# A change to a kernel

A Trainium2 kernel in Tile. Each change is traced through the code before it is run; then its result is given, and at the end why.

## The inputs

From the reference program:

~~~python
D_MODEL = 1024
BATCH = 1
SEQ = 512
DEPTH = 1
D_RNN = D_MODEL // 2
N_RNN_BLOCKS = 8
RNN_BLOCK = D_RNN // N_RNN_BLOCKS
CONV_WIDTH = 4
CONV_LEFT = 2
LRU_C = 8.0
N_ATTN_HEADS = 8
HEAD_DIM = 64
D_ATTN = N_ATTN_HEADS * HEAD_DIM
DILATED_PATTERNS = ((128, 1), (512, 4), (2048, 16))
Q_BLOCK = 128
N_BUCKETS = 32
MAX_DISTANCE = 1024
D_MIX = D_RNN + D_ATTN
D_IN = 2 * D_RNN + 3 * D_ATTN
D_FF = 4 * D_MODEL
EPS = 1e-6
NEG_INF = -1e30
kernel_name = "hybrid_rglru_dilated_attn_block"
_drawn_inputs = setup_inputs
def setup_inputs(seed: int = 0) -> dict:
    key = jax.random.key(seed)
    ks = jax.random.split(key, 24)
    f32 = jnp.float32
    def nrm(k, shape, s):
        return jax.random.normal(k, shape, f32) * s
    def gain(k, shape):
        return 1.0 + 0.02 * jax.random.normal(k, shape, f32)
    def lam(k):
        u = jax.random.uniform(k, (DEPTH, D_RNN), f32, minval=0.9, maxval=0.999)
        s = u ** (1.0 / LRU_C)
        return jnp.log(s) - jnp.log1p(-s)
    return {
        "x": jax.random.normal(ks[0], (BATCH, SEQ, D_MODEL), f32),
        "attn_norm_g": gain(ks[1], (DEPTH, D_MODEL)),
        "w_in": nrm(ks[2], (DEPTH, D_MODEL, D_IN), D_MODEL ** -0.5),
        "conv_w": nrm(ks[3], (DEPTH, CONV_WIDTH, D_RNN), CONV_WIDTH ** -0.5),
        "conv_b": nrm(ks[4], (DEPTH, D_RNN), 0.01),
        "lru_wa_fwd": nrm(ks[5], (DEPTH, N_RNN_BLOCKS, RNN_BLOCK, RNN_BLOCK), RNN_BLOCK ** -0.5),
        "lru_ba_fwd": nrm(ks[6], (DEPTH, D_RNN), 0.01),
        "lru_wx_fwd": nrm(ks[7], (DEPTH, N_RNN_BLOCKS, RNN_BLOCK, RNN_BLOCK), RNN_BLOCK ** -0.5),
        "lru_bx_fwd": nrm(ks[8], (DEPTH, D_RNN), 0.01),
        "lru_lam_fwd": lam(ks[9]),
        "lru_wa_bwd": nrm(ks[10], (DEPTH, N_RNN_BLOCKS, RNN_BLOCK, RNN_BLOCK), RNN_BLOCK ** -0.5),
        "lru_ba_bwd": nrm(ks[11], (DEPTH, D_RNN), 0.01),
        "lru_wx_bwd": nrm(ks[12], (DEPTH, N_RNN_BLOCKS, RNN_BLOCK, RNN_BLOCK), RNN_BLOCK ** -0.5),
        "lru_bx_bwd": nrm(ks[13], (DEPTH, D_RNN), 0.01),
        "lru_lam_bwd": lam(ks[14]),
        "rel_bias": nrm(ks[15], (N_BUCKETS, N_ATTN_HEADS), 0.5),
        "norm_rnn_g": gain(ks[16], (DEPTH, D_RNN)),
        "norm_attn_g": gain(ks[17], (DEPTH, D_ATTN)),
        "w_out": nrm(ks[18], (DEPTH, D_MIX, D_MODEL), D_MIX ** -0.5),
        "mlp_norm_g": gain(ks[19], (DEPTH, D_MODEL)),
        "w_up": nrm(ks[20], (DEPTH, D_MODEL, D_FF), D_MODEL ** -0.5),
        "w_down": nrm(ks[21], (DEPTH, D_FF, D_MODEL), D_FF ** -0.5),
        "final_norm_g": gain(ks[22], (D_MODEL,)),
    }
def setup_inputs(seed=0):
    import zlib
    import numpy as np
    out = dict(_drawn_inputs(seed))
    spreads = {}
    factors = {'lru_ba_fwd': 41.056,
     'lru_bx_fwd': 31.713,
     'lru_ba_bwd': 41.651,
     'lru_bx_bwd': 30.773,
     'norm_rnn_g': 74.933,
     'norm_attn_g': 79.315,
     'mlp_norm_g': 14.172,
     'final_norm_g': 22.615}
    for name, (base, spread) in spreads.items():
        noise = np.random.default_rng([zlib.crc32(name.encode()), seed]).standard_normal(out[name].shape)
        drawn = base * np.exp(spread * noise) if base else spread * noise
        out[name] = __import__('jax').numpy.asarray(drawn.astype(out[name].dtype))
    for name, factor in factors.items():
        out[name] = (out[name] * factor).astype(out[name].dtype)
    return out
~~~

## The kernel

This version passes the check below. Parts that the changes do not touch are left out, as marked.

~~~python
import math
from collections import deque
from contextlib import ExitStack
import numpy as np
import concourse.bass as bass
import concourse.tile as tile
from concourse import mybir
from concourse._compat import with_exitstack
from concourse.masks import make_identity
FT = mybir.dt.float32
FR = mybir.dt.float32r
AF = mybir.ActivationFunctionType
OP = mybir.AluOpType
P = 128
S = 512
D = 1024
KD = D // P
NH = 8
DH = 64
NBUCK = 32
# ... lines 21 to 29 left out
HF = NF // 2
NQ = HF // 4
# ... lines 32 to 48 left out
OSEQ = ("11", "21", "s2", "s3", "s4", "s1", "22")
RSEQ = ("11", "s2", "s3", "s4", "s1", "21", "22")
# ... lines 51 to 56 left out
NW = 3 * P
CW = 2 * P
def bias_onehot():
# ... lines 60 to 64 left out
        half = window // (2 * dil)
# ... lines 66 to 74 left out
    oh = np.zeros((NBUCK + 1, NW + CW), np.float32)
    oh[NBUCK, :] = NEG
    idx = np.arange(rel.size)
    keep = (m > 0) & ((np.abs(rel) <= NEAR) == (idx < NW))
    oh[bucket[keep], idx[keep]] = 1.0
    oh[NBUCK, idx[keep]] = np.log(m[keep].astype(np.float64)).astype(np.float32)
    return bias_rows(oh)
# ... lines 82 to 85 left out
def hybrid_kernel(ctx: ExitStack, tc, xw, xn, w_in, w_v, w_out, w_up, w_dn, gates, vecs, rel, onehot, fg, out):
    nc = tc.nc
    consts = ctx.enter_context(tc.tile_pool(name="consts", bufs=1))
    big = ctx.enter_context(tc.tile_pool(name="big", bufs=1))
    stream = ctx.enter_context(tc.tile_pool(name="stream", bufs=3))
    work = ctx.enter_context(tc.tile_pool(name="work", bufs=1))
    dram = ctx.enter_context(tc.tile_pool(name="dram", bufs=1, space=bass.MemoryType.DRAM))
    psum = ctx.enter_context(tc.tile_pool(name="psum", bufs=1, space=bass.MemoryType.PSUM))
# ... lines 94 to 97 left out
    def g_(name, dt=FT, shape=(P, S)):
        return work.tile(list(shape), dt, name=name, tag="g", bufs=NG)
    def small(name, w):
        return work.tile([P, w], FT, name=name, tag="sm%d" % w, bufs=8)
    def ps_(name, tag):
        return psum.tile([P, S], FT, name=name, tag=tag, bufs={"pj": 4, "gs": 2, "et": 2}[tag])
# ... lines 104 to 119 left out
    pwarm = ps_("pwarm", "et")
# ... lines 121 to 123 left out
        ts, tt = nc.gpsimd.tensor_scalar, nc.gpsimd.tensor_tensor
# ... lines 125 to 135 left out
        tt(z, z, e8, op=OP.mult)
        tt(z2, z, z, op=OP.mult)
# ... lines 138 to 143 left out
        tt(pl, pl, z, op=OP.mult)
        ts(pl, pl, 2.0, None, op0=OP.mult)
        tt(sp, pl, sp, op=OP.add)
# ... lines 147 to 163 left out
    cu, cq, cd_ = {}, {}, []
    for h in range(2):
# ... lines 166 to 172 left out
        cd_.append(len(chunks))
        for a, b in (("11", "s1"), ("s2", "22"), ("s3", "21")):
            for q in range(NQ):
                chunks.extend([(h, a, q), (h, b, q)])
        chunks.extend([(h, "s4", q) for q in range(NQ)])
    C_V, C_G, C_QK, C_WO, C_WA = 4, 8, 12, 20, 27
    raws, splits = {}, {}
# ... lines 180 to 182 left out
    def source(c):
# ... lines 184 to 187 left out
        return ublock(*c[:3]) if len(c) == 4 else wblock(*c)
    def oblock(b, half=1):
        return w_out[int(half), int(b[1]) - 1, int(b[0]) - 1]
    def wblock(h, b, q):
        return w_dn[h, int(b[1]) - 1, (int(b[0]) - 1) * NQ + q]
    plain = deque(i for i, c in enumerate(chunks) if c is not None and not (isinstance(c, tuple) and c[1][0] in "st"))
    def emit_dma():
        if plain:
            i = plain.popleft()
            r = stream.tile([P, 1024], FT, name="wraw", tag="wraw", bufs=3)
            nc.sync.dma_start(r, source(chunks[i]))
            raws[i] = r
    held, swap = {}, {}
    ON_DVE = (7, 8, 9)
    BY_DMA = [C_WA + OSEQ.index(w) for w in ("s2", "s3", "s4")]
    for (h, f0, kind), i in cq.items():
        if kind == "11" and (h, f0) != (0, 4):
            swap[i], swap[i + 1] = i + 1, i
    negs = {}
    def conv_neg(i, lo):
        act(lo, raws[i], AF.Copy, scale=-1.0)
        nc.gpsimd.dma_start(lo, raws[i], accum_op=OP.add)
# ... lines 210 to 221 stand in the diff
            if i in ON_DVE:
                nc.vector.tensor_copy(hi, raws[i])
            else:
                act(hi, raws[i], AF.Copy)
    def conv_lo(i):
        if i < len(chunks):
            i = swap.get(i, i)
            r = raws.pop(i)
            if i not in BY_DMA:
                lo = stream.tile([P, 1024], FR, name="wlo", tag="wlo", bufs=4)
                nc.vector.tensor_tensor(lo, r, f(splits[i][0]), op=OP.subtract)
                splits[i] += (lo,)
            c = chunks[i]
            if isinstance(c, tuple) and c[0] in ("o", "r"):
                if c[1][0] != "s":
                    emit_dma()
                elif c == ("r", "s2"):
                    nc.gpsimd.dma_start(r, oblock("21", 0), accum_op=OP.add)
                    raws[C_WO + RSEQ.index("s4")] = r
            elif isinstance(c, tuple) and len(c) == 4:
                h, kind, f0 = c[:3]
                if kind == "t1" and cq[h, f0, "t2"] not in raws:
                    nc.gpsimd.dma_start(r, ublock(h, "22", f0), accum_op=OP.add)
                    raws[cq[h, f0, "t2"]] = r
                elif kind == "22":
                    t = raws[cq[h, f0, "t3"]]
                    nc.vector.tensor_tensor(t, t, r, op=OP.add)
                elif kind in ("t2", "21"):
                    held[kind] = r
                    if len(held) == 2:
                        t = held.pop("t2")
                        nc.vector.tensor_tensor(t, t, held.pop("21"), op=OP.add)
                        raws[cq[h, f0, "t4"]] = t
                        emit_dma()
                if kind in ("11", "22"):
                    emit_dma()
# ... lines 258 to 265 stand in the diff
        if k == 2:
            conv_hi(c + 3)
        elif k == 4:
            conv_lo(c + 3)
    def feed_q(c, k):
        if k == 1:
            conv_hi(c + 3)
        elif k == 5:
            conv_lo(c + 3)
    def mm3(o, a, b, first, last, on=False):
        nc.tensor.matmul(o, lhsT=a[0], rhs=b[0], start=bool(first), stop=False, skip_group_check=on)
        nc.tensor.matmul(o, lhsT=a[0], rhs=b[1], start=False, stop=False, skip_group_check=on)
        nc.tensor.matmul(o, lhsT=a[1], rhs=b[0], start=False, stop=bool(last), skip_group_check=on)
    gwr = {}
    def gate_load(t):
        gwr[t] = g_("gwr", shape=(P, 4 * DH))
        nc.sync.dma_start(gwr[t], gates[t])
    h_hi = big.tile([P, KD, S], FR, name="h_hi", tag="bigA")
    h_lo = big.tile([P, KD, S], FR, name="h_lo", tag="bigB")
    XW = S + 3 * P
    xwt, w3 = [], []
    for k in range(KD):
        if 4 <= k < 7:
            xwt.append(stream.tile([P, 1024], FT, name="wraw", tag="wraw", bufs=3)[:, :XW])
        else:
            xwt.append(work.tile([P, 1024], FT, name="tw", tag="tw", bufs=4)[:, :XW])
        if k < 2:
            nc.sync.dma_start(xwt[k][:, :S], xw[k][:, :S])
            nc.sync.dma_start(xwt[k][:, S:], xw[k][:, S:])
        else:
            nc.sync.dma_start(xwt[k], xw[k])
    sqx = {}
    def cvx(k):
        x, w = xwt[k][:, :S], xwt[k][:, S:]
        act(h_hi[:, k, :], x, AF.Copy, scale=vec("ag", k))
        hi, lo = g_("w3h", FR), g_("w3l", FR)
        if k == 0:
            nc.vector.tensor_copy(hi[:, :3 * P], w)
        else:
            act(hi[:, :3 * P], w, AF.Copy)
        stt(h_lo[:, k, :], x, vec("ag", k), f(h_hi)[:, k, :], op0=OP.mult, op1=OP.subtract)
        nc.vector.tensor_tensor(lo[:, :3 * P], w, f(hi)[:, :3 * P], op=OP.subtract)
        w3.append((hi, lo))
    def sq(k):
# ... lines 310 to 316 stand in the diff
    next(spc)
    for k in range(1, KD):
        cvx(k)
        sq(k)
        if k >= 2:
            addsq(k - 1)
    emit_dma()
    for t in range(4):
        gate_load(t)
    emit_dma()
    addsq(7)
    emit_dma()
    def hk(k):
        return (h_hi[:, k, :], h_lo[:, k, :])
    def wk(c, k):
        if c < 3:
            return tuple(t[:, c * P:(c + 1) * P] for t in w3[k])
        hi, lo = splits[c]
        return (hi[:, k * P:(k + 1) * P], lo[:, k * P:(k + 1) * P])
    def fan(t, c, n, w):
        base = t[:, c:c + 1]
        return bass.AP(tensor=base.tensor, offset=base.offset, ap=[base.ap[0]] + ([[1, n]] if n > 1 else []) + [[0, w]])
    def rows_of(cols, tag):
        pr = ps_("prow", tag)
        for tt in range(4):
            nc.tensor.transpose(pr[:, tt * P:(tt + 1) * P], cols(tt), ident)
        return pr
# ... lines 344 to 350 left out
    def row_tile(cols, tag):
        pr = rows_of(lambda tt: fan(cols, tt, 1, P), tag)
        r = g_("rrow")
        act(r, pr, AF.Copy)
# ... lines 355 to 357 left out
        for tt in range(4):
            nc.tensor.matmul(pc[:, tt:tt + 1], lhsT=ss[:, tt * P:(tt + 1) * P], rhs=ones[:, 0:1], start=True, stop=True)
        return pc[:, 0:4]
    pxr = {t: ps_("pxr", "pj") for t in range(3)}
    for k in range(KD):
        if k == KD - 1:
            rcol = rstd_cols(col_sums(sqx[0], "et"), D)
# ... lines 365 to 369 left out
        for t in range(3):
            mm3(pxr[t], wk(t, k), hk(k), False, k == KD - 1)
    relt = consts.tile([NB3, P], FT, name="relt")
    BCOL = (slice(0, NW), slice(NW, NW + CW))
    oht = [work.tile([NB3, S], FT, name="oht", tag="g", bufs=NG)[:, :n] for n in (NW, CW)]
    nbd = dram.tile([NH, NW + CW], FT, name="nbd")
    ohr = []
    relr = consts.tile([NB3, P], FR, name="relr")
    def bias_round(i):
# ... lines 379 to 382 left out
        t = work.tile([NB3, S], FR, name="ohr", tag="g", bufs=NG)[:, :(NW, CW)[i]]
# ... lines 384 to 387 left out
    def bias_prep():
        for i in range(2):
            n = (NW, CW)[i]
            pbz = ps_("pbias", "pj")
# ... lines 392 to 412 left out
    def conv_b(t):
        xr, c = xrt.pop(t), xc[t]
# ... lines 415 to 424 left out
    def lru_gates(t):
        pg = [ps_("pg", "pj") for _ in range(4)]
# ... lines 427 to 434 left out
    def lru_x(t):
        for m, x in ((1, xc[t]), (3, xcs.pop(t))):
# ... lines 437 to 452 left out
    def scan_ops(t):
        hs = []
        def one(d):
            def pre():
                r, ix, a = gact[t, 2 * d], gact.pop((t, 2 * d + 1)), lru_a[t, d]
# ... lines 458 to 460 left out
            def run():
                r, ix, a = gact.pop((t, 2 * d)), hs.pop(), lru_a.pop((t, d))
# ... lines 463 to 470 left out
        def pre1():
            keep = hs.pop()
# ... lines 473 to 481 left out
    def scan_ops_end(t):
        def both():
            hs, g = scanned.pop(t), gt.pop(t)
# ... lines 485 to 496 left out
        if half in ssy:
# ... lines 498 to 503 left out
    def rnn_cols():
        rc[0] = rstd_cols(col_sums(ssy[0], "et"), S)
        rc[2] = consts.tile([P, 4], FT, name="nrc0")
        nc.vector.tensor_scalar(rc[2], rc[0], -1.0, None, op0=OP.mult)
    def proj_thunks(c, tag, done):
        o = {}
        def mk(k):
            def run():
                if k == 0:
                    o["p"] = ps_("pp", tag)
                mm3(o["p"], wk(c, k), hk(k), k == 0, k == KD - 1)
                feed(c, k)
                if k == KD - 1:
                    done(o["p"])
            return run
        return [mk(k) for k in range(KD)]
# ... lines 520 to 528 left out
    pxr[3] = ps_("pxr", "pj")
    def xmm(ks):
        for k in ks:
            mm3(pxr[3], wk(3, k), hk(k), k == 0, k == KD - 1)
    for i in (3, 4, 5):
        conv_hi(i)
    for i in (3, 4, 5):
        conv_lo(i)
    xmm((0,))
    rstd = row_tile(rcol, "et")
# ... lines 539 to 566 left out
    vtag = {0: "et", 2: "gs", 3: "gs", 1: "et"}
    steps = [(k, tt) for k in range(KD) for tt in (0, 2, 3, 1)]
    for n, (k, tt) in enumerate(steps):
# ... lines 570 to 572 left out
        hi, lo = splits[c]
        sl = slice((k % 2) * S, (k % 2 + 1) * S)
        tsl = slice(tt * P, (tt + 1) * P)
        mm3(pv[tt], (h_hi[:, k, tsl], h_lo[:, k, tsl]), (hi[:, sl], lo[:, sl]), k == 0, k == KD - 1)
# ... lines 577 to 582 left out
        if n == 6:
            conv_b(3)
            conv_lo(6)
        if n == 7:
            conv_hi(7)
            conv_lo(7)
        if n in (7, 9):
            bias_round((n - 7) // 2)
        if n == 12:
            conv_hi(8)
            conv_lo(8)
# ... lines 594 to 614 left out
    gsteps = [th for t in range(4) for th in proj_thunks(C_G + t, "pj", gate_done(t))]
# ... lines 616 to 635 left out
    et, en, zs = {}, {}, {}
# ... lines 637 to 639 left out
    def att_s(p, u0):
        if u0 == 0:
            pfar[p] = [ps_("pf", "pj") for _ in range(2)]
        pnear[p] = [ps_("pn", "gs") for _ in range(2)]
        for u in (u0, u0 + 1):
            k0, k1 = keys(u)
            o = (u - u0) * 2 * P + k0 - (320 - P * u)
            for c in range(4):
                r = slice(32 * c, 32 * c + 32)
                for e in range(2):
                    q = raw[p, 0][halves[e], u * P + 32 * c:u * P + 32 * c + 32]
                    nc.tensor.matmul(pnear[p][e][r, o:o + k1 - k0], lhsT=q, rhs=raw[p, 1][halves[e], k0:k1],
                                     start=u == u0, stop=True, skip_group_check=True)
        for u in range(4) if u0 == 0 else ():
            for c in range(4):
                r = slice(32 * c, 32 * c + 32)
                for e in range(2):
                    q = raw[p, 0][halves[e], u * P + 32 * c:u * P + 32 * c + 32]
                    nc.tensor.matmul(pfar[p][e][r, u * P:(u + 1) * P], lhsT=q, rhs=raw[p, 2][halves[e], (3 - c) * P:(4 - c) * P],
                                     start=u == 0, stop=True, skip_group_check=True)
# ... lines 660 to 676 left out
    def att_e(p, u):
# ... lines 678 to 681 left out
        for e in range(2):
# ... lines 683 to 686 left out
            nc.vector.tensor_tensor_reduce(t[:, o + a:o + a + n], pnear[p][e][:, b:b + n], tws[h][0][:, a:a + n],
                                           1.0, mf.pop((h, u)), OP.add, OP.min, mn)
            v = t[:, 64:3 * P] if u == 3 else t[:, :P + a + n]
            act(v, v, AF.Exp, scale=-1.0, bias=mn, accum_out=zs[p][:, 2 * u + e:2 * u + e + 1])
        if u == 3:
            for n in range(3):
                del raw[p, n]
            del tws[2 * p], tws[2 * p + 1]
    BLOCKS = {"a": ((0, 0), (1, 1), (1, 0), (2, 1)), "b": ((2, 0), (3, 1), (0, 1), (3, 0)), "c": ((0, 2), (1, 2), (2, 2), (3, 2))}
    def att_t(h, x):
        pt = ps_("pt", "et")
        for i, (u, b) in enumerate(BLOCKS[x]):
            c = (2 if u == 3 else 0) if b == 2 else b + (u != 3)
            nc.tensor.transpose(pt[:, i * P:(i + 1) * P], en[h][u][:, c * P:(c + 1) * P], ident)
        t = g_("ett")
        act(t, pt, AF.Copy)
        et[h, x] = t
        if x == "c":
            del en[h]
    zrow, rzbs = {}, {}
    def att_z(p):
        rz = small("rz", 8)
        nc.vector.reciprocal(rz, zs.pop(p))
        rzb = g_("rzb")
        nc.vector.tensor_copy(rzb, fan(rz, 0, 8, DH))
# ... lines 712 to 718 stand in the diff
        y_add(1)
    at, osum, osp = {}, {}, {}
    tl, tr = slice(0, TH), slice(TH, S)
    osb = {}
    def o_tiles(n):
        if n not in osp:
            osp[n] = (g_("oh", FR), g_("ol", FR))
        return osp[n]
    def o_src(n, k):
        return at[k][:, tl] if n == "11" else osum[n, k]
    def o_hi(n, k):
        act(o_tiles(n)[0][:, k * TH:(k + 1) * TH], o_src(n, k), AF.Copy)
    def o_lo(n, k):
        hi, lo = osp[n]
        c = slice(k * TH, (k + 1) * TH)
        nc.vector.tensor_tensor(lo[:, c], o_src(n, k), f(hi)[:, c], op=OP.subtract)
    def o_his(n):
        act(o_tiles(n)[0], osb[n], AF.Copy)
    def o_los(n):
        nc.vector.tensor_tensor(osp[n][1], osb[n], f(osp[n][0]), op=OP.subtract)
    def o_hi2(k):
        act(o_tiles(k)[0], at[2 + k], AF.Copy)
    def o_lo2(k):
        nc.vector.tensor_tensor(osp[k][1], at[2 + k], f(osp[k][0]), op=OP.subtract)
    def o_sum(n, k):
# ... lines 744 to 747 left out
        if n == "s1":
            nc.vector.tensor_tensor(o, at[k + 2][:, tr], a[:, tr], op=OP.subtract)
        elif n == "s2":
            stt(o, a[:, tl], -1.0, osum["s1", k], op0=OP.mult, op1=OP.subtract)
        elif n == "s3":
            nc.vector.tensor_tensor(o, a[:, tl], a[:, tr], op=OP.subtract)
        else:
            stt(o, osum["s2", k], -1.0, at[k + 2][:, tl], op0=OP.mult, op1=OP.subtract)
    def o_part(w, tt, k):
        if w in ("21", "s4"):
            c = slice((w == "s4") * TH + tt * P, (w == "s4") * TH + (tt + 1) * P)
            return [t[:, c] for t in osp[k]]
        return [t[:, k * TH + tt * P:k * TH + (tt + 1) * P] for t in osp[w]]
    def att_av(p):
        pav = ps_("pav", "et" if p < 2 else "gs")
        hs = [2 * p, 2 * p + 1]
        half = [pav[halves[e], :] for e in range(2)]
        def av(o, v, x, c, first, last):
            for e, h in enumerate(hs):
                nc.tensor.matmul(o(half[e]), lhsT=v[:, h * DH:(h + 1) * DH], rhs=c(et[h, x]),
                                 start=first, stop=last, skip_group_check=True)
# ... lines 769 to 775 left out
        for h in hs:
            for x in "abc":
                del et[h, x]
# ... lines 779 to 783 left out
    def av_y(p, pav):
        y = g_("yp")
        o = cols4(y, S - 1, (-P, 4), (-1, 4), (-4, 32))
        v = [x.rearrange("p (u c a) -> p u c a", u=4, c=4) for x in (pav, zrow.pop(p))]
# ... lines 788 to 793 left out
    def q_thunks(p, is_k, tag="pj"):
        c = C_QK + 2 * p + 1 - is_k
        o = {}
        def mk(k):
            def run():
                if k == 0:
                    o["p"] = ps_("pqk", tag)
                mm3(o["p"], wk(c, k), hk(k), k == 0, k == KD - 1)
                feed_q(c, k)
                if k == KD - 1:
                    (k_evac if is_k else q_evac)(p, o["p"])
            return run
        return [mk(k) for k in range(KD)]
    x1, x1n = {}, {}
    rsb, rsp = {}, {}
    def r_sum(n):
        o = rsb[n] = g_("rsum")
        for k in range(2):
            c = slice(k * TH, (k + 1) * TH)
            a, b = yrnn[k], yrnn[k + 2]
            if n == "s1":
                nc.vector.tensor_tensor(o[:, c], b[:, tr], a[:, tr], op=OP.subtract)
            elif n == "s2":
                stt(o[:, c], a[:, tl], -1.0, rsb["s1"][:, c], op0=OP.mult, op1=OP.subtract)
            elif n == "s3":
                nc.vector.tensor_tensor(o[:, c], a[:, tl], a[:, tr], op=OP.subtract)
            else:
                stt(o[:, c], rsb["s2"][:, c], -1.0, b[:, tl], op0=OP.mult, op1=OP.subtract)
# ... lines 822 to 825 left out
    def r_hi(n):
        rsp[n] = (g_("rh", FR), g_("rl", FR))
# ... lines 828 to 832 left out
    def r_part(w, tt, k):
        if w in ("21", "s4"):
            c = (w == "s4") * TH + tt * P
# ... lines 836 to 838 left out
    OEND = {"11": (0, 0), "21": (0, 0), "s1": (1, 1), "22": (0, 1), "s2": (0, 1), "s3": (1, 1), "s4": (1, 0)}
    def wo_thunks():
        pw = {}
        def mk(j, w, tt, k):
            b = {"21": "c", "s1": "b", "22": "b"}.get(w, "a")
            new = w in ("11", "21", "s1")
            def run():
                if new and k == 0:
                    pw[b, tt] = ps_("pwr", "pj")
                o = pw[b, tt]
                hi, lo = splits[C_WO + j]
                sl = slice(k * S, (k + 1) * S)
                mm3(o, r_part(w, tt, k), (hi[:, sl], lo[:, sl]), k == 0 and new, k == 1, True)
# ... lines 852 to 854 left out
                if m == 3:
                    conv_lo(C_WO + j + 3)
# ... lines 857 to 865 left out
    def load_r(w, bs):
        t = work.tile([P, 1024], FT, name="tw", tag="tw", bufs=4)
        nc.sync.dma_start(t, oblock(bs[0], 0))
        for b in bs[1:]:
            nc.gpsimd.dma_start(t, oblock(b, 0), accum_op=OP.add)
        raws[C_WO + RSEQ.index(w)] = t
# ... lines 872 to 888 left out
    for n in (5, 3, 1):
        fillers.insert(len(fillers) - n // 2, wt.pop(0))
    fillers.append(None)
    fillers.extend(wt)
    def load_x():
        xb = big.tile([P, KD, S], FT, name="x1", tag="bigA")
# ... lines 895 to 898 left out
        sums = (("s2", ("11", "12", "22")), ("s3", ("12", "22")), ("s1", ("11", "12")))
        for i, (n, bs) in enumerate(sums):
            raws[C_WA + OSEQ.index(n)] = ws[:, i, :]
            nc.sync.dma_start(ws[:, i, :], oblock(bs[0]))
        for i, (n, bs) in enumerate(sums):
            for b in bs[1:]:
                nc.gpsimd.dma_start(ws[:, i, :], oblock(b), accum_op=OP.add)
        raws[C_WA + OSEQ.index("s4")] = ws[:, 3, :]
    def sum_s4():
        s2, s4 = [raws[C_WA + OSEQ.index(n)] for n in ("s2", "s4")]
        nc.sync.dma_start(s4, s2)
        nc.gpsimd.dma_start(s4, oblock("21"), accum_op=OP.add)
    def rnn_end(t):
        last[t]()
    def rnn_sq(t):
        y_sq(yrnn[t], 0)
    def scaled(t):
        return lambda: act(yrnn[t], yrnn[t], AF.Copy, scale=vec("yg", t))
    def end(t):
        return lambda: rnn_end(t)
    def sq_(t):
        return lambda: rnn_sq(t)
    def add():
        y_add(0)
    def op(fn, *a):
        return lambda: fn(*a)
    plan = {(0, 0, 0): [end(0)], (0, 0, 2): [sq_(0), add], (0, 1, 0): [end(1)],
            (0, 1, 1): [sq_(1)],
            (0, 2, 3): [add], (0, 3, 1): [scaled(0)], (0, 3, 4): [op(load_r, "s2", ("11", "12", "22"))],
            (1, 0, 1): [scaled(1)], (1, 0, 2): [end(2)], (1, 1, 1): [op(load_r, "s3", ("12", "22"))],
# ... lines 929 to 935 stand in the diff
    for i in range(3):
        plan.setdefault((i, 1, 0), []).append(lambda p=i + 1: k_far(p))
    def beside(*key):
        for e in plan.pop(key, ()):
            e()
    for n in range(PRE):
        fill(1)
    assert not scans
    for key, fs in (((3, 3, 0), [(o_sum, "s3", 0), (o_sum, "s3", 1), (sum_s4,)]),
                    ((3, 3, 4), [(neg_first,)]),
                    ((4, 1, 4), [(o_sum, "s1", 0), (o_sum, "s2", 0), (o_sum, "22", 0)]),
                    ((4, 2, 0), [(o_hi, "11", 0), (o_hi, "11", 1)]),
                    ((4, 2, 1), [(o_lo, "11", 0), (o_lo, "11", 1), (o_hi2, 0)]),
                    ((4, 2, 4), [(o_his, "s3"), (o_lo2, 0)]),
                    ((4, 3, 0), [(o_los, "s3"), (act, warm, epsb, AF.Sqrt)])):
        plan[key] = [op(*a) for a in fs]
    FILL = {(3, u): (1, 1, 1, 0) for u in range(4)}
# ... lines 953 to 960 stand in the diff
                    load_tw(2 * i + 2)
                    load_tw(2 * i + 3)
# ... lines 963 to 968 stand in the diff
                    late_s.append(av_y(*late_y.pop()))
            if i < 4:
                if u == 0:
                    att_f(i, 0)
                    att_f(i, 1)
                att_e(i, u)
                if u == 1:
                    att_f(i, 2)
                    att_f(i, 3)
            if u == 0 and i >= 1:
                att_z(i - 1)
            beside(i, u, 0)
            fill(FILL.get((i, u), (1, 1, 1, 1))[0])
            beside(i, u, 1)
            fill(FILL.get((i, u), (1, 1, 1, 1))[1])
            if u == (2 if i == 4 else 0) and i >= 2:
                att_y(i - 2)
            beside(i, u, 2)
            fill(FILL.get((i, u), (1, 1, 1, 1))[2])
            beside(i, u, 3)
            fill(FILL.get((i, u), (1, 1, 1, 1))[3])
            beside(i, u, 4)
            if i == 0:
                v_far(u)
            if u == 3 and 1 <= i < 4:
                att_av(i - 1)
    assert not plan
    def load_t(half, n, f0):
        t = work.tile([P, 1024], FT, name="tw", tag="tw", bufs=4)
        nc.sync.dma_start(t, ublock(half, "12", f0))
        for b in {"t1": ("11",), "t2": ("11", "22"), "t3": ()}[n]:
# ... lines 1000 to 1013 stand in the diff
        g = 2 * i + tt
        if w in ("s4", "21", "s1", "22"):
            x1n[g, n] = g_("x1n")
        stt(x1n.get((g, n), x1[g, n]), po[b][tt], (nrc if n else rc[1])[:, g:g + 1], x1[g, n], op0=OP.mult, op1=OP.add)
    def h2_t(k, tag):
        if not hb:
            hb["h"] = big.tile([P, KD, S], FR, name="h2h", tag="bigB")
            hb["l"] = big.tile([P, KD, S], FR, name="h2l", tag="bigC")
        pt = ps_("pxt", tag)
        n, j = k // 4, k % 4
        for tt in range(4):
            nc.tensor.transpose(pt[:, tt * P:(tt + 1) * P], x1n[tt, n][:, j * P:(j + 1) * P], ident)
        act(hb["h"][:, k, :], pt, AF.Copy, scale=vec("mg", k))
        hm[k] = g_("hm")
        act(hm[k], pt, AF.Copy, scale=vec("mg", k))
    def h2_l(k):
        nc.vector.tensor_tensor(hb["l"][:, k, :], hm[k], f(hb["h"])[:, k, :], op=OP.subtract)
    att_av(3)
    att_y(3)
# ... lines 1033 to 1038 stand in the diff
    fill(5)
    cs = col_sums(ssy[1], "gs")
    rc[1] = consts.tile([P, 4], FT, name="rc1")
    act(rc[1], cs, AF.Sqrt, scale=1.0 / S, bias=epsb)
    nc.vector.reciprocal(rc[1], rc[1])
    nrc = consts.tile([P, 4], FT, name="nrc")
    nc.vector.tensor_scalar(nrc, rc[1], -1.0, None, op0=OP.mult)
    o_los("s2")
    o_his("s1")
    fill(len(fillers))
    o_his("22")
    def cv(j):
        return {0: lambda: conv_hi(C_WA + j), 3: lambda: conv_lo(C_WA + j)}
# ... lines 1052 to 1063 stand in the diff
                BES[w][i]()
        if w in ("s3", "s4", "s1"):
            load_t(0, {"s3": "t1", "s4": "t2", "s1": "t3"}[w], 4)
    h2h, h2l = hb["h"], hb["l"]
    ssn = {}
    r2 = {}
    def x1_sq(tt, n):
        s = small("ssn", 1)
        scr = g_("scr")
        act(scr, x1n[tt, n], AF.Square, accum_out=s)
        ssn[tt, n] = s
        if n == 1:
            r = consts.tile([P, 1], FT, name="r2_%d" % tt)
            nc.vector.tensor_tensor(r, ssn[tt, 0], s, op=OP.add)
            nc.vector.tensor_scalar(r, r, 1.0 / D, EPS, op0=OP.mult, op1=OP.add)
            nc.vector.reciprocal(r, r)
            r2[tt] = r
    rb, opa, opsplit, opdone = {}, {}, {}, set()
    def h2k(k):
        return (h2h[:, k, :], h2l[:, k, :])
    def up_pair(q):
        p = q % (HF // 4)
# ... lines 1086 to 1089 left out
        for n in ("s1", "s2", "s3", "22"):
            opa[n, p] = g_("as")
        a11, a21, a12, a22 = rb[p, 0], rb.pop((p, 1)), rb[q, 0], rb[q, 1]
        e, s2, s3, s4 = [opa[n, p] for n in ("s1", "s2", "s3", "22")]
        def end():
            stt(s4, s2, -1.0, a12, op0=OP.mult, op1=OP.subtract)
            opdone.add(p)
        opq.append(lambda: nc.vector.tensor_tensor(e, a22, a21, op=OP.subtract))
        opq.append(lambda: stt(s2, a11, -1.0, e, op0=OP.mult, op1=OP.subtract))
        opq.append(lambda: nc.vector.tensor_tensor(s3, a11, a21, op=OP.subtract))
# ... lines 1100 to 1116 left out
    SUMS = ("t1", "t2", "t3", "22")
# ... lines 1118 to 1120 left out
    def h_sums(k):
# ... lines 1122 to 1125 left out
        a, b = hm.pop(k), hm.pop(k + 4)
        e, s2, s3, s4 = [hsum[n, m][:, c] for n in SUMS]
        nc.vector.tensor_tensor(e, b[:, right], a[:, right], op=OP.subtract)
        stt(s2, a[:, left], -1.0, e, op0=OP.mult, op1=OP.subtract)
        nc.vector.tensor_tensor(s3, a[:, left], a[:, right], op=OP.subtract)
        stt(s4, b[:, left], -1.0, s2, op0=OP.mult, op1=OP.subtract)
# ... lines 1132 to 1142 left out
    def h_hi(n, m):
        hsp[n, m] = (g_("hh", FR), g_("hl", FR))
        act(hsp[n, m][0], hsum[n, m], AF.Copy)
    def h_lo(n, m):
        nc.vector.tensor_tensor(hsp[n, m][1], hsum.pop((n, m)), f(hsp[n, m][0]), op=OP.subtract)
# ... lines 1148 to 1187 left out
    def a_parts(w, q):
        return {"11": lambda: rb[q, 0], "21": lambda: rb[q + HF // 4, 0], "s4": lambda: rb[q + HF // 4, 1]}.get(w, lambda: opa[w, q])()
    def a_hi(w, q):
        if w == "s1":
            t = work.tile([P, 1024], FR, name="tw", tag="tw", bufs=4)
            hi, lo = t[:, :S], t[:, S:]
        else:
            hi, lo = g_("ah", FR), g_("al", FR)
        act(hi, a_parts(w, q), AF.Copy)
        opsplit[w, q] = (hi, lo)
    def a_lo(w, q):
        hi, lo = opsplit[w, q]
        nc.vector.tensor_tensor(lo, a_parts(w, q), f(hi), op=OP.subtract)
        if w in ("s1", "s2", "s3", "22"):
# ... lines 1202 to 1219 left out
    def fin(tt):
        r = rfs.pop(tt)
# ... lines 1222 to 1237 left out
    def fin_right(tt, p, b):
# ... lines 1239 to 1245 left out
        o = work.tile([P, 1024], FT, name="tw", tag="tw", bufs=4)
        act(o[:, AC:], xf[tt][:, AC:], AF.Copy, scale=r)
        nc.scalar.dma_start(rows[:, AC:], o[:, AC:])
        nc.vector.tensor_scalar(o[:, :AC], xf[tt][:, :AC], r, None, op0=OP.mult)
        nc.sync.dma_start(rows[:, :AC], o[:, :AC])
    def fin_other(tt):
        fin_half(tt, 1)
        if tt == 3:
            act(sso[3, 1], sso[3, 1], AF.Identity, scale=1.0 / D, bias=epsb)
        if tt == 3:
            xf[tt] = work.tile([P, 1024], FT, name="tw", tag="tw", bufs=4)
            x = xf[tt][:, S:]
        else:
            x = xf[tt] = g_("xf")
        nc.vector.tensor_tensor(x, x1n[tt, 1], fgt[1], op=OP.mult)
    def load_s1(half, ts, qs=range(NQ)):
        for q in qs:
            t = ts[:, q, :]
            nc.sync.dma_start(t, wblock(half, "11", q))
            nc.gpsimd.dma_start(t, wblock(half, "12", q), accum_op=OP.add)
            raws[cd_[half] + 2 * q + 1] = t
    def load_s3(half, q):
# ... lines 1268 to 1273 stand in the diff
    nr2 = {}
    for half in range(2):
        c0, cd = cu.get((half, 0)), cd_[half]
        rb_done.clear()
        opdone.clear()
        seq = chunks[cd:cd + 7 * NQ]
        todo = deque((w, q) for _, w, q in seq)
        start = 0
        if half == 0:
            start = 3
            pu = [ps_("pu", "pj") for _ in range(start)]
            for k in range(KD):
                if k == 1:
                    for j in range(4, 8):
                        h2_t(j, "et" if j < 6 else "gs")
                        h2_l(j)
                for i in range(start):
                    mm3(pu[i], wk(c0 + i, k), h2k(k), k == 0, k == KD - 1)
                    if i == 0:
                        feed(c0, k)
                if k in (2, 3, 4, 5):
                    h_sums(k - 2)
# ... lines 1296 to 1301 left out
            conv_lo(c0 + 4)
# ... lines 1303 to 1305 left out
            conv_lo(c0 + 5)
            up_evac(2, pu[2])
        def scale_neg():
            nonlocal ts
            ts = big.tile([P, NQ, 1024], FT, name="ts", tag="bigA")
# ... lines 1311 to 1317 left out
        def up_tile(ff, late=()):
            p = ps_("pu", "pj")
            c = cu[half, ff]
            for k in range(KD):
                mm3(p, wk(c, k), h2k(k), k == 0, k == KD - 1)
                feed(c, k)
                if (ff, k) in late:
                    late[ff, k]()
# ... lines 1326 to 1331 left out
        def up_step(kind, f0, late):
            bank, keep = banks.setdefault(f0, {}), keeps.setdefault(f0, {})
            x = {"t1": "c", "22": "c", "21": "b"}.get(kind, "a")
            if x not in bank:
                bank[x] = ps_("pu", {"a": "pj" if (half, f0) == (1, 0) else "gs", "b": "pj", "c": "et"}[x])
            c = cq[half, f0, kind]
            hi, lo = splits[c]
            for n in range(8):
                e, k = n // 4, n % 4
                sl = slice(n * P, (n + 1) * P)
                mm3(bank[x][:, e * TH:(e + 1) * TH], (hi[:, sl], lo[:, sl]), h_part(kind, k),
# ... lines 1343 to 1346 left out
                if (f0, kind, n) in late:
                    late[f0, kind, n]()
# ... lines 1349 to 1360 left out
        def load_1(q):
            def run():
                nonlocal ts
                if half == 1 and q == 0:
                    ts = big.tile([P, NQ, 1024], FT, name="ts", tag="bigA")
                load_s1(half, ts, (q,))
            return run
        late = {}
        qs = QUADS[half]
        for f0, f1 in zip(qs, qs[1:]):
            late[f0, "t2", 0] = lambda f1=f1: load_t(half, "t1", f1)
            late[f0, "22", 0] = lambda f1=f1: load_t(half, "t3", f1)
        if half == 0:
            late.update({(4, "11", 0): split_h("t2", 0), (4, "11", 5): split_h("t2", 1), (4, "t1", 1): split_h("22", 0), (4, "t1", 6): split_h("22", 1),
# ... lines 1375 to 1377 left out
        else:
            late.update({(0, "11", 1): split_h(*HSEQ[6]), (0, "t1", 1): split_h(*HSEQ[7])})
        if half == 0:
            late[8, "t3", 4], late[12, "11", 4], late[12, "t2", 1], late[12, "t2", 7] = [load_1(q) for q in range(4)]
        else:
            late[12, "t3", 4], late[4, "11", 4], late[4, "t2", 1], late[4, "t2", 7] = [load_1(q) for q in range(4)]
        for kind, f0 in up_steps(half)[start:]:
            ready = set(opdone)
            st["step"] = st.get("step", 0) + 1
            if kind == "n":
                up_tile(f0, late)
            else:
                up_step(kind, f0, late)
# ... lines 1391 to 1397 left out
        def evac(w, tt, p):
            if w == "11":
                add(p, 0, tt, 0)
            elif w == "s1":
                add(p, 1, tt, 1)
            elif w == "s2":
# ... lines 1404 to 1406 left out
            elif w == "s3":
# ... lines 1408 to 1412 left out
        def dmm(j, dst, tt, k2, c=slice(0, S), new=False):
            _, w, q = seq[j]
            hi, lo = splits[cd + j]
            sl = slice(k2 * S + c.start, k2 * S + c.stop)
            ah, al = opsplit[w, q]
            tsl = slice(k2 * TH + tt * P, k2 * TH + (tt + 1) * P)
            mm3(dst[tt][:, c], (ah[:, tsl], al[:, tsl]), (hi[:, sl], lo[:, sl]), new or q == 0 and k2 == 0 and w in ("11", "s1", "21"), q == NQ - 1 and k2 == 1, True)
        def dfeed(j, m):
            if m == 0:
                conv_hi(cd + j + 3)
            elif m == 1:
                conv_lo(cd + j + 3)
# ... lines 1425 to 1429 left out
        dtag = {"11": "gs", "s1": "et", "21": "pj"}
        dst = {}
        assert len(todo) <= 25
        for j in range(7 * NQ):
            _, w, q = seq[j]
            if q == 0:
                if w in dtag:
                    dst[w] = [ps_("pd", dtag[w]) for _ in range(2)]
                else:
                    dst[w] = dst["s1" if w == "22" else "11"]
            if w == "s4" and half == 1:
                break
            for tt in range(2):
                for k2 in range(2):
                    dmm(j, dst[w], tt, k2)
                    dfeed(j, 2 * tt + k2)
                if q == NQ - 1:
                    evac(w, tt, dst[w][tt])
            if w == "s1":
                del opsplit[w, q]
                load_s3(half, q)
            if j in S3_AT:
                for x in S3_AT[j]:
                    sum_s3(half, x)
            if half == 0 and j == 16:
                load_t(1, "t1", 0)
            if half == 0 and j == 22:
                load_t(1, "t3", 0)
            if half == 0 and j >= HJ:
                h_load(j - HJ)
            if half == 0 and j >= HJ + 2:
                h_hi(*HSEQ[j - HJ - 2])
# ... lines 1462 to 1468 stand in the diff
        if half == 1:
            b = 6 * NQ
            for j in range(b, b + NQ):
                for k2 in range(2):
                    dmm(j, dst["s4"], 0, k2)
                    dfeed(j, 2 + k2)
                if j == b:
                    conv_hi(cd + b + 3)
                    conv_lo(cd + b + 3)
                    fin_other(2)
                if j == b + 1:
                    fin_half(0, 0)
                    fin_r(0)
                if j == b + 2:
                    fin_half(1, 0)
                    fin(0)
                    fin_r(1)
                    fin_other(3)
            evac("s4", 0, dst["s4"][0])
            fin_half(2, 0)
            fin(1)
            fin_r(2)
            fin(2)
            ks = [(j, k2) for j in range(b, b + NQ) for k2 in range(2)]
            for j, k2 in ks[:-NL]:
                dmm(j, dst["s4"], 1, k2)
            for j, k2 in ks[-NL:]:
                dmm(j, dst["s4"], 1, k2, el)
            pr = ps_("pd", "pj")
            for j, k2 in ks[-NL:]:
                dmm(j, [None, pr], 1, k2, er, (j, k2) == ks[-NL])
            bl = fin_left(3, dst["s4"][1])
            fin_right(3, pr, bl)
def kernel(**inputs):
# ... lines 1503 to 1511 left out
    xT = a["x"][0].T.reshape(KD, P, S)
    arrs["xw"] = cont(np.concatenate([xT, wi[:, :3 * P].reshape(KD, P, 3 * P)], axis=2))
    arrs["xn"] = cont(a["x"][0].reshape(4, P, 2, S).transpose(0, 2, 1, 3).reshape(8, P, S))
    arrs["w_in"] = cont(wi[:, :2048].reshape(KD, P, 16, P).transpose(2, 1, 0, 3).reshape(16, P, 1024))
    arrs["w_v"] = cont(wi[:, 2048:].reshape(4, 2, P, S).transpose(0, 2, 1, 3).reshape(4, P, 1024))
    arrs["w_out"] = cont(a["w_out"][0].reshape(2, 2, 2, P, 2, S).transpose(0, 4, 1, 3, 2, 5).reshape(2, 2, 2, P, 1024))
    arrs["w_up"] = cont(a["w_up"][0].reshape(KD, P, NF, P).transpose(2, 1, 0, 3).reshape(NF, P, 1024))
# ... lines 1519 to 1549 left out
~~~

## The check

Each version is built for the chip and then run in the instruction-level simulator with its race detector on. The run must end, and the outputs must be finite and agree with the reference within bounds. A version can fail by a data race, a semaphore race, a deadlock, NaN or inf, wrong values, a read of memory that it has not written, or a refusal by the build. The simulator fills memory that was never written with NaN and refuses most reads of bytes that still belong to an earlier tile. Tile gives a tile its slot at its first write; tiles of one tag take their slots in the order in which the code first writes them, while other ready work may be reordered; a deadlock over slots is found when the kernel is built.

## Change 1, to the kernel above

~~~diff
--- before.py
+++ after.py
@@ -210,12 +210,14 @@
         negs[i] = lo
     def neg_first():
         conv_neg(BY_DMA[0], work.tile([P, 1024], FR, name="tw", tag="tw", bufs=4))
+    def neg_next(i):
+        conv_neg(i, stream.tile([P, 1024], FR, name="wlo", tag="wlo", bufs=4))
     def conv_hi(i):
         if i < len(chunks):
             i = swap.get(i, i)
             hi = stream.tile([P, 1024], FR, name="whi", tag="whi", bufs=4)
-            if i + 1 in BY_DMA[1:]:
-                conv_neg(i + 1, stream.tile([P, 1024], FR, name="wlo", tag="wlo", bufs=4))
+            if i + 1 == BY_DMA[2]:
+                neg_next(i + 1)
             splits[i] = (hi,)
             if i in BY_DMA:
                 splits[i] += (negs.pop(i),)
@@ -258,8 +260,9 @@
             elif isinstance(c, tuple) and c[1][0] == "s":
                 nxt = {"s1": ("s2", "22"), "s2": ("s4", "21")}.get(c[1])
                 if nxt:
-                    nc.gpsimd.dma_start(r, wblock(c[0], nxt[1], c[2]), accum_op=OP.add)
                     raws[cd_[c[0]] + {"s2": 2 * NQ + 2 * c[2], "s4": 6 * NQ + c[2]}[nxt[0]]] = r
+                    if (c[0], c[1]) != (1, "s2"):
+                        nc.gpsimd.dma_start(r, wblock(c[0], nxt[1], c[2]), accum_op=OP.add)
             else:
                 emit_dma()
     def feed(c, k):
@@ -310,7 +313,7 @@
         sqx[k] = g_("sqx")
         act(sqx[k], xwt[k][:, :S], AF.Square)
     def addsq(k):
-        nc.vector.tensor_tensor(sqx[0], sqx[0], sqx.pop(k), op=OP.add)
+        (nc.gpsimd if k == KD - 2 else nc.vector).tensor_tensor(sqx[0], sqx[0], sqx.pop(k), op=OP.add)
     cvx(0)
     next(spc)
     sq(0)
@@ -712,7 +715,7 @@
         rzbs[p] = rzb
     def att_r(p):
         rzb = rzbs.pop(p)
-        pr = rows_of(lambda tt: rzb[:, tt * P:(tt + 1) * P], "et" if p < 3 else "gs")
+        pr = rows_of(lambda tt: rzb[:, tt * P:(tt + 1) * P], ("pj", "pj", "et", "gs")[p])
         zrow[p] = g_("zrow")
         act(zrow[p], pr, AF.Copy)
     def att_y(p):
@@ -929,7 +932,7 @@
             (1, 1, 0): [sq_(2)], (1, 1, 2): [end(3)], (1, 1, 3): [scaled(2)], (1, 1, 4): [add],
             (1, 2, 0): [sq_(3)], (1, 2, 2): [scaled(3)], (1, 2, 4): [op(r_hi, "11")],
             (1, 3, 0): [op(r_sum, "s1")], (1, 3, 2): [op(r_lo, "11")], (1, 3, 3): [add], (1, 3, 4): [op(r_sum, "s2")] + [op(first_x, g, n) for n in range(2) for g in range(2)],
-            (2, 0, 0): [op(r_hi, "s2")], (2, 0, 1): [op(load_r, "s1", ("11", "12"))], (2, 0, 2): [rnn_cols], (2, 0, 4): [op(r_sum, "s3")],
+            (2, 0, 0): [op(r_hi, "s2")], (2, 0, 1): [op(load_r, "s1", ("11", "12"))], (2, 0, 4): [op(r_sum, "s3")],
             (2, 1, 2): [op(r_lo, "s2"), op(r_hi, "s3")], (2, 1, 4): [op(r_sum, "22")],
             (2, 2, 0): [op(r_lo, "s3"), op(r_hi, 2)], (2, 2, 3): [op(r_hi, 3)], (2, 2, 4): [op(r_lo, 2)],
             (2, 3, 2): [op(r_hi, "s1")], (3, 0, 2): [op(r_hi, "22")], (3, 1, 2): [op(r_lo, 3)], (3, 2, 2): [op(r_lo, "s1")], (3, 3, 2): [op(r_lo, "22")]}
@@ -953,8 +956,10 @@
     FILL.update({(4, 0): (0, 1, 0, 0), (4, 1): (0, 1, 0, 0), (4, 2): (0, 1, 0, 1), (4, 3): (0, 0, 0, 0)})
     for i in range(5):
         for u in range(4):
-            if u == 2 and i >= 1:
+            if u == 2 and i >= 3:
                 att_r(i - 1)
+            if (i, u) == (2, 1):
+                rnn_cols()
             if i < 4 and u in (0, 2):
                 att_s(i, u)
                 if i < 3 and u == 0:
@@ -963,6 +968,8 @@
             if i >= 1 and u < 3:
                 att_t(2 * i - 2, "abc"[u])
                 att_t(2 * i - 1, "abc"[u])
+                if u == 1 and i < 3:
+                    att_r(i - 1)
                 while late_s:
                     late_s.pop()()
                 if late_y:
@@ -1000,14 +1007,23 @@
             nc.gpsimd.dma_start(t, ublock(half, b, f0), accum_op=OP.add)
         raws[cq[half, f0, n]] = t
     hb, hm, po = {}, {}, {}
-    def wo_m(w, tt, k):
+    def wo_m(w, tt, k, late=False):
         b, tag = {"21": ("c", "pj"), "s1": ("b", "gs"), "22": ("b", "gs")}.get(w, ("a", "et"))
         new = w in ("11", "21", "s1")
         if new and tt == 0 and k == 0:
             po[b] = [ps_("pwo", tag) for _ in range(2)]
         hi, lo = splits[C_WA + OSEQ.index(w)]
         sl = slice(k * S, (k + 1) * S)
-        mm3(po[b][tt], o_part(w, tt, k), (hi[:, sl], lo[:, sl]), k == 0 and new, k == 1, True)
+        if not late:
+            mm3(po[b][tt], o_part(w, tt, k), (hi[:, sl], lo[:, sl]), k == 0 and new, k == 1, True)
+            return
+        oh, ol = o_part(w, tt, k)
+        for x in (oh, ol):
+            nc.tensor.matmul(po[b][tt], lhsT=x, rhs=hi[:, sl], start=False, stop=False, skip_group_check=True)
+        if k == 1:
+            for k2 in range(2):
+                nc.tensor.matmul(po[b][tt], lhsT=o_part(w, tt, k2)[0], rhs=lo[:, k2 * S:(k2 + 1) * S],
+                                 start=False, stop=k2 == 1, skip_group_check=True)
     def wo_x(w, tt):
         b = {"21": "c", "s1": "b", "22": "b"}.get(w, "a")
         i, n = OEND[w]
@@ -1033,6 +1049,7 @@
     o_hi2(1)
     o_sum("s1", 1)
     o_sum("s2", 1)
+    neg_next(BY_DMA[1])
     o_his("s2")
     o_sum("22", 1)
     o_lo2(1)
@@ -1052,12 +1069,12 @@
     BES = {w: cv(i + 3) for i, w in enumerate(OSEQ)}
     BES["21"].update({1: lambda: o_los("s1")})
     BES["s2"].update({1: lambda: o_los("22")})
-    BES["s1"].update({1: lambda: h2_t(0, "pj"), 2: lambda: h2_t(1, "pj"), 3: lambda: (conv_lo(C_WA + 8), h2_l(0))})
-    BES["22"].update({1: lambda: h2_t(2, "pj"), 2: lambda: (h2_t(3, "pj"), conv_lo(C_WA + 9)), 3: lambda: (h2_l(1), h2_l(2), h2_l(3))})
+    BES["s1"].update({2: lambda: (h2_t(0, "pj"), h2_t(1, "pj")), 3: lambda: (conv_lo(C_WA + 8), h2_l(0))})
+    BES["22"].update({2: lambda: (h2_t(2, "pj"), h2_t(3, "pj"), conv_lo(C_WA + 9)), 3: lambda: (h2_l(1), h2_l(2), h2_l(3))})
     for w in OSEQ:
         for i in range(4):
             tt, k = i // 2, i % 2
-            wo_m(w, tt, k)
+            wo_m(w, tt, k, w in ("s2", "s3", "s4"))
             if k == 1:
                 wo_x(w, tt)
             if i in BES[w]:
@@ -1268,6 +1285,8 @@
         t = work.tile([P, 1024], FT, name="tw", tag="tw", bufs=4)
         nc.sync.dma_start(t, wblock(half, "12", q))
         raws[cd_[half] + 4 * NQ + 2 * q] = t
+    def sum_s4d(q):
+        nc.gpsimd.dma_start(raws[cd_[1] + 6 * NQ + q], wblock(1, "21", q), accum_op=OP.add)
     def sum_s3(half, q):
         nc.gpsimd.dma_start(raws[cd_[half] + 4 * NQ + 2 * q], wblock(half, "22", q), accum_op=OP.add)
     ts = None
@@ -1462,7 +1481,9 @@
                 h_lo(*HSEQ[j - HJ - 2])
             if half == 1 and j in (4 * NQ, 4 * NQ + 1):
                 fin_other(j - 4 * NQ)
-            if half == 1 and j == 2 * NQ:
+            if half == 1 and 15 <= j < 15 + NQ:
+                sum_s4d(j - 15)
+            if half == 1 and j == 0:
                 fgt = [g_("fgt") for _ in range(2)]
                 for n in range(2):
                     nc.sync.dma_start(fgt[n], bass.AP(tensor=fg.tensor, offset=fg.offset + n * S, ap=[[0, P], [1, S]]))
~~~

### Trace

1. Hunks in order.
   - `neg_next(i)` is added. `conv_hi` calls it only for `BY_DMA[2]` (tag wlo, 4 slots).
   - `conv_lo`: half 1 `s2` no longer adds block 21, but still sets `raws`.
   - `addsq`: k = 6 moves to gpsimd.
   - `att_r`: PSUM tags become pj, pj, et, gs.
   - `rnn_cols` leaves the plan at (2,0,2) and runs at (2,1).
   - `att_r` for i = 1, 2 moves from u = 2 to u = 1, after `att_t`.
   - `wo_m` gets `late`, a new matmul order for s2, s3, s4.
   - `neg_next(BY_DMA[1])` is called after `att_y(3)`.
   - `h2_t` calls are regrouped.
   - `sum_s4d` is added, at j = 15..18 of half 1.
   - The `fgt` load moves from j = 8 to j = 0.

2. `BY_DMA` is 27 + (2, 3, 4) = 29, 30, 31. Formerly `conv_hi(29)` made the negative for 30 and `conv_hi(30)` made it for 31. Now `i + 1 == BY_DMA[2]` fires at `conv_hi(30)` only, and 30 is made by the explicit call. Does `raws[30]` exist at that call? The loop that sets `raws[C_WA + OSEQ.index(n)] = ws[:, i, :]` sets 29 and 30 together, and `neg_first` already read 29 at (3,3,4). `conv_lo(30)`, which pops the raw, comes at `BES["11"][3]`. `negs.pop(30)` runs in `conv_hi(30)` at `BES["11"][0]`. The name is written before it is read.

3. Can wlo's 4 slots deadlock, since 30's tile now lives across the fillers? In a wo thunk the matmuls precede `conv_lo(C_WO + j + 3)` at m == 3. Before that point the live tiles are j, j+1, j+2 plus neg30: four. At m == 3 tile j has had its last matmul, so j+3 takes its slot: four again. Chunk 29's negative is in tw. At `BES["11"][0]` the live tiles are 27, 28, neg30, neg31: four. Chunk 32's tile comes at `BES["s2"][3]`, after 27 and 28 are consumed. The count stays at the limit and never needs a fifth.

4. Are `conv_neg`'s accesses ordered? The ScalarE write of `lo`, then the accumulating gpsimd DMA into it from a finished sum, are both tile accesses with tracked dependencies. The accumulating cast belongs on gpsimd (SWDGE), as the Trainium skill's DMA page requires.

5. Deferred s4 sum. w_dn blocks per half: HF is 16 (4096/128/2) and NQ is 4. The sequence is 11/s1 at 0..7, s2/22 at 8..15, s3/21 at 16..23, s4 at 24..27. s2 sits at j = 8, 10, 12, 14, and its `conv_lo` is fed at j = 5, 7, 9, 11. That sets `raws[cd_[1] + 24 + q]` without the DMA. `sum_s4d(q)` runs at j = 15, 16, 17, 18. Chunk 24's `conv_hi` is fed at j = 21, and 25 at j = 22. The loop breaks only at j = 24. Each addition therefore precedes its reader, all four q are covered, and key `cd_[1] + 6 * NQ + q` equals the key written. Half 0 still takes the immediate DMA, since `(c[0], c[1]) != (1, "s2")` holds there.

6. Is the buffer r overwritten too early? The add comes after both s2 readers, `hi` and `lo`, in program order, so the write-after-read is tracked.

7. `addsq(6)` on gpsimd: SBUF fp32 operands, with no PSUM. `addsq(7)` on VectorE then reads `sqx[0]`, a tracked cross-engine dependency. Legal and ordered.

8. `att_r` in pj. At (1,1) and (2,1), `pfar[i]` holds two pj banks until `att_f(i, 2)` and `att_f(i, 3)`, which come later in the same u. A q/k projection holds one more. `pr` makes four of 4. Would a started w_out group (two banks for "11") make it five? That could be a genuine deadlock: `zrow` must be written before later g tiles. The wt thunks are inserted only near the end of the list: `fillers.insert(len(fillers) - n // 2, ...)` with n = 5, 3, 1. Three pairs of q/k projections are 48 thunks, and `fill` consumes 16 per i. Pair 3 must be done by the start of i = 3, so the first inserts fall late in i = 2, past (2,1). The filler list and PRE are in left-out lines, so an exact count is not available. The estimate leaves a few slots of margin.

9. Does `att_r` at u = 1 have its input? `att_z(i - 1)` runs at u = 0 and sets `rzbs`. `zrow.pop` is in `av_y`, which comes no earlier than `att_av(i - 1)`, at u = 3 or later. For i = 3, 4 the condition `u == 2 and i >= 3` covers p = 2, 3. Every p has exactly one call. In the g pool `rzb` leaves earlier as `zrow` arrives, so the net count is unchanged.

10. `rnn_cols` at (2,1): `ssy[0]` was complete by the `add` at (1,3,3). `rc[0]` and `rc[2]` are first needed in the w_out evacuations, late in i = 2 by step 8's estimate. The `plan.pop` for (2,0,2) is simply empty, and `assert not plan` stays satisfied.

11. `wo_m` late. For each k it issues oh·hi and ol·hi, and at k == 1 oh(k2)·lo(k2) for k2 = 0, 1. Total per tt: six products, the same as two `mm3`. All use `start=False`, and s2, s3, s4 continue bank "a", opened by "11" with `start` at k == 0. Each tt has its own tile, so no other group's bits are cleared. `wo_x` comes after k == 1, when the last product is issued. `sl` slices hi at k, and lo at k2 * S : (k2+1) * S. The values agree.

12. `h2_t(0)` and `h2_t(1)` at i = 2 of s1 need `x1n[0..3, 0]`. These come from "21" (OEND (0,0)) and "s4" ((1,0)), both earlier. `h2_l(0)` follows at i = 3. For "22", `h2_t(2)`, `h2_t(3)` and `conv_lo(C_WA + 9)` are at 2, with `h2_l(1..3)` at 3. `conv_hi` at 0 remains from `cv`. In pj, "21" has released its two banks by then, and two transposes fit.

13. `fgt` at j = 0 takes two g tiles eight steps sooner. Does that exhaust NG? NG is left out. At the start of half 1's down phase the h sums and splits of the up phase (about 16 g tiles) have had their last reads, whereas half 0 reloads them in its own down phase. Half 1 thus has slack. The readers, `fin_other` at j = 16 and later, stay after the load. No cycle is visible.

14. Weighing: arithmetic, names and orders close. The riskiest access is `att_r` into pj at (2,1), whose margin rests on the late insertion of wt by `fillers.insert(len(fillers) - n // 2, wt.pop(0))`. Next comes the longer-lived wlo tile, closed by the m == 3 placement of `conv_lo`, and then g pressure from `fgt`. If a failure came it would most likely be a slot deadlock; the forecast is that the version passes.

Verdict before the run: it passes the check (chance of passing: 80 in 100).

### Result

The version passed the check. It also gave the right result on a Trainium2 chip.

## Why change 1 passed

A near version deadlocked:

~~~text
DeadlockException: Deadlock detected!
Tile wraw_1982 (needed by I-1983, InstDMACopy from kernel.py::198) is waiting for a slot of tag 'wraw' (without tag= or offset=, a tile's tag is its name) of pool 'stream' (bufs=3); all of that tag's slots are held by wraw_1111, wraw_1178, wraw_1367.
Tile ts_3103 (needed by I-3175, InstDMACopy from kernel.py::1281) is waiting for a slot of tag 'bigA' of pool 'big' (bufs=1); all of that tag's slots are held by x1_1765.
Tile prow_1940 (needed by I-1941, InstMatmult from kernel.py::345) is waiting for a slot of tag 'pj' of pool 'psum' (bufs=4); all of that tag's slots are held by pf_1819, pf_1820, pwr_1733, pwr_1761.
[cut]
~~~

From that version to this one:

~~~diff
--- before.py
+++ after.py
@@ -716,5 +716,5 @@
     def att_r(p):
         rzb = rzbs.pop(p)
-        pr = rows_of(lambda tt: rzb[:, tt * P:(tt + 1) * P], "pj" if p < 3 else "gs")
+        pr = rows_of(lambda tt: rzb[:, tt * P:(tt + 1) * P], ("pj", "pj", "et", "gs")[p])
         zrow[p] = g_("zrow")
         act(zrow[p], pr, AF.Copy)
@@ -957,5 +957,5 @@
     for i in range(5):
         for u in range(4):
-            if (i, u) == (4, 2):
+            if u == 2 and i >= 3:
                 att_r(i - 1)
             if (i, u) == (2, 1):
@@ -969,5 +969,5 @@
                 att_t(2 * i - 2, "abc"[u])
                 att_t(2 * i - 1, "abc"[u])
-                if u == 1 and i < 4:
+                if u == 1 and i < 3:
                     att_r(i - 1)
                 while late_s:
~~~

The easiest place to break is the PSUM bank for `att_r(2)`. At (3, 1), `pfar[3]` holds two "pj" banks from `att_s(3, 0)` until `att_f(3, 2)` and `att_f(3, 3)`, which come later in that same u. By i = 3 the w_out thunks have begun, and `pw[b, tt] = ps_("pwr", "pj")` keeps banks across several chunks. Two of each fill all four.

The near version took "pj" for every p < 3 and called `att_r` at u = 1 for i < 4. Its message shows this: `prow_1940` waits on "pj", held by `pf_1819`, `pf_1820`, `pwr_1733` and `pwr_1761`. The calls for p = 0 and 1 are the same in both versions and pass here, so the waiting call is `att_r(2)`. The "wraw" and "bigA" waits are likely queued behind it.

Here `("pj", "pj", "et", "gs")[p]` gives p = 2 an "et" bank, and `if u == 2 and i >= 3` moves its call past the `att_f` reads. Both are what the kernel before change 1 already had for p = 2. At that point the printed "et" users are `att_t` transposes, each evacuated at once by `act`, while pair 2's `pav` uses "gs". The two changes were made together; which alone suffices is not run. For p = 0 and 1, "pj" fits, by step 8's estimate because no w_out pair is open yet; the filler list that decides this is left out. The deciding rule is the code's `"pj": 4` with Tile's slot order; the message confirms it.

The trace in hindsight. The forecast was right. Step 8 decided it: it asked whether an open w_out group with `pfar` and `pr` needs a fifth "pj" bank, and called that "a genuine deadlock". The near version's message shows that kind of wait. Step 8 tested only i = 1 and 2; step 9 placed p = 2 in time. Its "et" bank needed no new check, since change 1 leaves both the tag and the loop point of `att_r(2)` as they were in the passing kernel.

The recounts hold: 48 thunks, twelve fills left from (2, 1); s4 sums at j = 15 to 18 before `conv_hi` at 21; four wlo tiles.

Step 8's margin rested on the left-out filler list and PRE, and step 13 on the left-out NG. The pass settles both, as well as the wlo doubt in step 3.

To carry over. When a PSUM tile is moved to another tag or an earlier loop point, count that tag's live banks at every trip that makes the call, including banks held across thunks by an interleaved accumulation, and check the last trips separately from the first.
